# A change to a kernel

A Trainium2 kernel in Tile. Each change is traced through the code before it is run; then its result is given, and at the end why.

## The inputs

From the reference program:

~~~python
D_MODEL = 1024
BATCH = 1
SEQ = 1024
DEPTH = 2
HEAD_DIM = 64
ROT_DIM = HEAD_DIM // 4
ROPE_THETA = 500000.0
BLOCK = 128
NORM_EPS = 1e-6
RWKV_HEADS = 6
RWKV_WIDTH = RWKV_HEADS * HEAD_DIM
DECAY_RANK = 64
ICL_RANK = 64
GN_EPS = 64e-5
DECAY_SCALE = math.exp(-0.5)
DSA_HEADS = 4
DSA_WIDTH = DSA_HEADS * HEAD_DIM
IDX_HEADS = 8
IDX_DIM = 32
IDX_ROT_DIM = IDX_DIM // 4
DSA_TOPK = 256
DIL_WINDOWS = (128, 512, 2048)
DIL_RATES = (1, 4, 16)
DIL_GROUPS = 3
DIL_HEADS_PER_GROUP = 2
DIL_HEADS = DIL_GROUPS * DIL_HEADS_PER_GROUP
DIL_WIDTH = DIL_HEADS * HEAD_DIM
MIX_WIDTH = RWKV_WIDTH + DSA_WIDTH + DIL_WIDTH
PLE_DIM = 256
RWKV_COLS = (RWKV_WIDTH, RWKV_WIDTH, RWKV_WIDTH, RWKV_WIDTH, DECAY_RANK, ICL_RANK)
RWKV_IN_WIDTH = 4 * RWKV_WIDTH + DECAY_RANK + ICL_RANK
DSA_COLS = (DSA_WIDTH, HEAD_DIM, HEAD_DIM, IDX_HEADS * IDX_DIM, IDX_DIM, IDX_HEADS, DSA_WIDTH)
DSA_IN_WIDTH = 2 * DSA_WIDTH + 2 * HEAD_DIM + IDX_HEADS * IDX_DIM + IDX_DIM + IDX_HEADS
def setup_inputs(seed: int = 0) -> dict:
    key = jax.random.key(seed)
    ks = jax.random.split(key, 20)
    f32 = jnp.float32
    nrm = lambda kk, shape, scale: scale * jax.random.normal(kk, shape, f32)
    L = DEPTH
    return {
        'x': nrm(ks[0], (BATCH, SEQ, D_MODEL), 1.0),
        'p': nrm(ks[1], (DEPTH, BATCH, SEQ, PLE_DIM), 1.0),
        'norm_g': 1.0 + nrm(ks[2], (L, D_MODEL), 0.05),
        'w_in': nrm(ks[3], (L, D_MODEL, IN_COLS), D_MODEL ** -0.5),
        'tshift_mu': jax.random.uniform(ks[4], (L, RWKV_IN_WIDTH), f32),
        'rwkv_w0': jax.random.uniform(ks[5], (L, RWKV_WIDTH), f32, -6.0, 1.0),
        'rwkv_w_up': nrm(ks[6], (L, DECAY_RANK, RWKV_WIDTH), DECAY_RANK ** -0.5),
        'rwkv_a0': nrm(ks[7], (L, RWKV_WIDTH), 0.5),
        'rwkv_a_up': nrm(ks[8], (L, ICL_RANK, RWKV_WIDTH), ICL_RANK ** -0.5),
        'rwkv_k_k': 0.85 + nrm(ks[9], (L, RWKV_WIDTH), 0.05),
        'rwkv_k_a': 1.0 + nrm(ks[10], (L, RWKV_WIDTH), 0.05),
        'rwkv_r_k': nrm(ks[11], (L, RWKV_HEADS, HEAD_DIM), 0.1),
        'rwkv_ln_g': 1.0 + nrm(ks[12], (L, RWKV_WIDTH), 0.05),
        'rwkv_ln_b': nrm(ks[13], (L, RWKV_WIDTH), 0.01),
        'w_out': nrm(ks[14], (L, MIX_WIDTH, D_MODEL), 0.5 * MIX_WIDTH ** -0.5),
        'ple_norm_g': 1.0 + nrm(ks[15], (L, D_MODEL), 0.05),
        'ple_w_gate': nrm(ks[16], (L, D_MODEL, D_MODEL), D_MODEL ** -0.5),
        'ple_w_proj': nrm(ks[17], (L, PLE_DIM, D_MODEL), 0.5 * PLE_DIM ** -0.5),
        'final_norm_g': 1.0 + nrm(ks[18], (D_MODEL,), 0.05),
    }
def setup_inputs(seed=0):
    import zlib
    import numpy as np
    out = dict(_drawn_inputs(seed))
    spreads = {}
    factors = {'rwkv_w_up': 5.729,
     'rwkv_k_k': 18.848,
     'rwkv_k_a': 5.14,
     'rwkv_ln_g': 5.996,
     'rwkv_ln_b': 28.68,
     'ple_norm_g': 7.76}
    for name, (base, spread) in spreads.items():
        noise = np.random.default_rng([zlib.crc32(name.encode()), seed]).standard_normal(out[name].shape)
        drawn = base * np.exp(spread * noise) if base else spread * noise
        out[name] = __import__('jax').numpy.asarray(drawn.astype(out[name].dtype))
    for name, factor in factors.items():
        out[name] = (out[name] * factor).astype(out[name].dtype)
    return out
~~~

## The kernel

This version passes the check below. Parts that the changes do not touch are left out, as marked.

~~~python
import math
from contextlib import ExitStack, contextmanager
import numpy as np
import concourse.bass as bass
import concourse.tile as tile
from concourse import mybir
from concourse._compat import with_exitstack
F32 = mybir.dt.float32
F32R = mybir.dt.float32r
BF = mybir.dt.bfloat16
I32 = mybir.dt.int32
AF = mybir.ActivationFunctionType
OP = mybir.AluOpType
AX = mybir.AxisListType
PSUM = bass.MemoryType.PSUM
DRAM = bass.MemoryType.DRAM
SEQ = 1024
D = 1024
DEPTH = 2
NT = SEQ // 128
RATES = (1, 4, 8)
THETA = 500000.0
GN_EPS = 64e-5
# ... lines 24 to 29 stand in the diff
    j = np.arange(SEQ)
    return (j % n) * rate + j // n
def _const_layout():
    parts = []
    def add(name, arr):
        a = np.zeros((128, arr.shape[1]), np.float32)
        a[:arr.shape[0]] = arr
        parts.append((name, a))
    p = np.arange(128)
    add("ident", np.eye(128))
    def rope(order, half):
        inv = (THETA ** (-np.arange(half) / half)).astype(np.float32)
        ang = order.astype(np.float32)[:, None] * inv[None]
        c, s = np.cos(ang.astype(np.float64)), np.sin(ang.astype(np.float64))
        lay = lambda t: t.reshape(NT, 128, 2 * half).transpose(1, 0, 2).reshape(128, -1)
        return lay(np.concatenate([c, c], 1)), lay(np.concatenate([-s, s], 1))
    for g, r in enumerate(RATES):
# ... lines 47 to 49 left out
    c, s = rope(np.arange(SEQ), 4)
    add("ic", c)
    add("is", s)
    k = np.arange(128)
    own = k[None] <= p[:, None]
    add("m_prev", np.where(k[None] >= p[:, None], 0, NEG))
    add("m_own", np.where(own, 0, NEG))
    add("m_two", np.where(own & (k[None] % 2 == p[:, None] % 2), 0, NEG))
    add("m_idx", np.where(own, 0, FLOOR))
    s, t = (p % 64)[:, None], np.arange(64)[None]
    add("gmask", np.concatenate([s < t, s <= t], 1))
    add("bones", (p[:, None] // 64 == np.arange(2)[None]))
# ... lines 62 to 68 stand in the diff
        off += a.shape[1]
    return lay, np.concatenate([a for _, a in parts], 1).astype(np.float32)
LAYOUT, CONSTS = _const_layout()
@with_exitstack
def tile_kernel(ctx, tc, x, p, norm_g, w_in, tshift_mu, rwkv_w0, rwkv_w_up, rwkv_a0, rwkv_a_up, rwkv_k_k,
                rwkv_k_a, rwkv_r_k, rwkv_ln_g, rwkv_ln_b, w_out, ple_norm_g, ple_w_gate, ple_w_proj,
                final_norm_g, consts, out, dbg=None, depth=DEPTH, stop=None):
    nc = tc.nc
# ... lines 77 to 84 stand in the diff
    SP.dma_start(cst, consts)
    def C(name):
        o, n = LAYOUT[name]
        return cst[:, o:o + n]
    ident = C("ident")
    mhalf = cp.tile([128, 1], F32, name="mhalf")
    POOL.memset(mhalf, -0.5)
    def bank(tag, bufs, shape=None, name=None):
        return ps.tile(shape or [128, 512], F32, tag=tag, bufs=bufs, name=name or tag)
# ... lines 94 to 111 stand in the diff
        ACT.copy(H, src)
        DVE.tensor_tensor(L, src, H.bitcast(F32), OP.subtract)
    def rstd_of(dst, ss, scale, eps):
        POOL.tensor_scalar(dst, ss, scale, eps, OP.mult, OP.add)
        POOL.tensor_tensor(dst, dst, mhalf.to_broadcast(list(dst.shape)), OP.pow)
    PRM = {}
    _n = 0
    for nm, cnt in (("mu", 13), ("w0", 3), ("a0", 3), ("kk", 3), ("ka", 3), ("rk", 3), ("lg", 3), ("lb", 3)):
        PRM[nm] = (_n, cnt)
        _n += cnt
    def params(i):
        rows = cp.tile([_n, 128], F32, name="prows")
        srcs = dict(mu=tshift_mu[i], w0=rwkv_w0[i], a0=rwkv_a0[i], kk=rwkv_k_k[i], ka=rwkv_k_a[i],
                    rk=rwkv_r_k[i].rearrange("h d -> (h d)"), lg=rwkv_ln_g[i], lb=rwkv_ln_b[i])
        for nm, (o, cnt) in PRM.items():
            SP.dma_start(rows[o:o + cnt], srcs[nm].rearrange("(a b) -> a b", b=128))
        t = pst()
        PE.transpose(t[:, :_n], rows, ident[:_n, :_n])
        prm = cp.tile([128, 64], F32, name="prm")
        DVE.tensor_copy(prm[:, :_n], t[:, :_n])
        col = {nm: prm[:, o:o + cnt] for nm, (o, cnt) in PRM.items()}
# ... lines 133 to 137 left out
        DVE.tensor_scalar(col["c1"], col["ka"], -0.5, 1.0, OP.mult, OP.add)
        for nm in ("w0", "a0", "kk", "ka"):
            DVE.tensor_scalar(col[nm], col[nm], 0.5, None, OP.mult)
        return col
    yT = dp.tile([D, SEQ], F32, name="yT")
# ... lines 143 to 145 left out
    zr = dp.tile([1664, SEQ], F32, name="zr")
# ... lines 147 to 149 left out
        junk = np_.tile([128, D], BF, name="th", bufs=1)
        ss = np_.tile([128, 2], F32, name="ss", bufs=4)
        ACT.activation(junk, xt, AF.Square, accum_out=ss[:, 0:1])
# ... lines 153 to 160 left out
    def wload(wp, W, cols, rows=D):
# ... lines 162 to 183 left out
    def rope(wk, z, cs, sn, half):
        h = z.shape[2]
        cs = cs.rearrange("p (t o r) -> p t o r", t=NT, o=1)
        sn = sn.rearrange("p (t o r) -> p t o r", t=NT, o=1)
        bc = [128, NT, h, half]
        tmp = wk.tile([128, NT * 4 * 16], F32, name="th")[:, :NT * h * 2 * half]
        tmp = tmp.rearrange("p (t h r) -> p t h r", t=NT, h=h)
# ... lines 191 to 229 left out
        z = dz.tile([128, NT, 256], F32, name="zt", bufs=2)
# ... lines 231 to 239 left out
        z = dz.tile([128, NT, 256], F32, name="zt", bufs=2)
# ... lines 241 to 258 left out
        for nm in ("qS", "kS", "ikS", "iq", "v", "iw"):
# ... lines 260 to 302 left out
                junk = da.tile([128, SEQ], BF, name="bias")
# ... lines 304 to 319 left out
    def dsa_mask(ds, da, d):
# ... lines 321 to 329 left out
        for qb in range(2, NT):
# ... lines 331 to 338 left out
            bias = da.tile([128, SEQ], BF, name="bias")
# ... lines 340 to 348 left out
    def silu2(pool, g):
        n = g.shape[2]
        for t in range(0, NT, 512 // n):
            gg = g[:, t:t + 512 // n]
            th = pool.tile([128, 512 // n, n], F32, name="th")
            ACT.activation(th, gg, AF.Tanh, scale=0.5)
            DVE.scalar_tensor_tensor(gg, th, 1.0, gg, OP.add, OP.mult)
    def dsa_attend(i, da, d):
        qS, kS, v = d["qS"], d["kS"], d["v"]
        for qb in range(NT):
            n = (qb + 1) * 128
            qc = slice(qb * 128, n)
            bias = da.tile([128, SEQ], BF, name="bias", bufs=2)[:, :n]
            SP.dma_start(bias, biasd[qb])
            sg = da.tile([128, 256], F32, name="sg", bufs=2)
            SP.dma_start(sg, sgd[qc])
            st = da.tile([128, 4, 4], F32, name="st", bufs=2)
            o = pso()
            for h in range(4):
                b = psa().rearrange("p a b -> p (a b)")
                for c0 in range(0, n, 512):
                    kc = slice(c0, min(n, c0 + 512))
                    PE.matmul(b[:, kc], qS[:, h, qc], kS[:, 0, kc], start=True, stop=False)
                    PE.matmul(b[:, kc], qS[:64, h, qc], kS[:64, 1, kc], start=False, stop=True)
                pr = da.tile([128, SEQ], F32, name="pr", bufs=2)
                DVE.tensor_tensor_reduce(pr[:, :n], b[:, :n], bias, 1.0, FLOOR, OP.add, OP.max,
                                         accum_out=st[:, 0, h:h + 1])
                POOL.tensor_scalar(st[:, 1, h:h + 1], st[:, 0, h:h + 1], -0.125, None, OP.mult)
                ACT.activation(pr[:, :n], pr[:, :n], AF.Exp, bias=st[:, 1, h:h + 1], scale=0.125,
                               accum_out=st[:, 2, h:h + 1])
                for k0 in range(0, qb + 1, 4):
                    m = min(4, qb + 1 - k0)
                    t = psta()
                    for k in range(m):
                        PE.transpose(t[:, k * 128:(k + 1) * 128], pr[:, (k0 + k) * 128:(k0 + k + 1) * 128], ident)
                    pT = da.tile([128, 512], F32, name="pT", bufs=2)
                    ACT.copy(pT[:, :m * 128], t[:, :m * 128])
                    for k in range(m):
                        PE.matmul(o[:, h * 64:(h + 1) * 64], pT[:, k * 128:(k + 1) * 128], v[:, k0 + k],
# ... lines 388 to 394 stand in the diff
            DVE.tensor_tensor(y, y, sg, OP.mult)
# ... lines 396 to 402 stand in the diff
    def residues(T, rate):
        names = "abcd"[:len(T.shape) - 1]
        lhs = " ".join(names)
        return T.rearrange(f"{lhs} (i r) -> {lhs} r i", r=rate)
    def group_order(rate):
# ... lines 408 to 419 left out
    def dil_group(i, gi, wp, dl, HT, LT, g):
# ... lines 421 to 439 left out
        g["O", gi] = O = dl.tile([128, NT, 128], F32, name=f"O{gi}")
        for tt in range(NT):
# ... lines 442 to 444 left out
            lo = 0 if prev else 128
            kc = slice(tt * 128 - 128 + lo, tt * 128 + 128)
            om, _ = LAYOUT["m_prev"]
            mask = cst[:, om + lo:om + 256] if gi < 2 else C("m_two")
            b = psa()
            pr = dl.tile([128, 2, 256], F32, name="d2", bufs=3)
            nm = dl.tile([128, 2], F32, name="nm", bufs=2)
# ... lines 452 to 475 left out
    def dil_join(dl, g):
# ... lines 477 to 484 left out
        tmp = dl.tile([128, NT, 2], F32, name="jt")
# ... lines 486 to 489 left out
        ACT.activation(e, e, AF.Exp, scale=0.125)
# ... lines 491 to 497 left out
        for gi in range(3):
# ... lines 499 to 505 left out
            O = g["O", gi].rearrange("p t (h e) -> p t h e", h=2)
# ... lines 507 to 510 left out
            for j in range(2):
# ... lines 512 to 516 left out
                else:
                    ACT.copy(yv[:, j * 512 // n:(j + 1) * 512 // n], t.rearrange("p (r i) -> p r i", i=n))
            SP.dma_start(yT[(5 + gi) * 128:(6 + gi) * 128], y)
    def rwkv_z(i, wp, rz, HT, LT, col):
        for f2 in range(0, 13, 2):
            m = min(2, 13 - f2)
            w = wload(wp, w_in[i], [(RW + f2 * 128, m * 128)])
            for e in range(m):
                f = f2 + e
                fc = slice(e * 128, e * 128 + 128)
                z = rz.tile([128, SEQ], F32, name="q4", bufs=3)
                last = rz.tile([128, 1], F32, name="last", bufs=2)
                mu, mu1 = col["mu"][:, f:f + 1], col["mu1"][:, f:f + 1]
                for j in range(2):
                    c = slice(j * 512, j * 512 + 512)
                    b = psz()
                    mm3(b, [((w[k][0][:, fc], w[k][1][:, fc]), (HT[:, k, c], LT[:, k, c])) for k in range(8)])
                    ACT.activation(z[:, c], b, AF.Copy, scale=mu1)
                    DVE.scalar_tensor_tensor(z[:, j * 512 + 1:j * 512 + 512], b[:, :511], mu,
                                             z[:, j * 512 + 1:j * 512 + 512], OP.mult, OP.add)
                    if j == 0:
                        DVE.tensor_scalar(last, b[:, 511:512], mu, None, OP.mult)
                    else:
# ... lines 540 to 718 stand in the diff
        hrow = lambda h: slice(h % 2 * 64, h % 2 * 64 + 64)
        hcol = lambda h: slice(h * 64, h * 64 + 64)
        for c in range(4):
            e, cp_ = c % 2, c // 2
            s0, s1 = S
            br = slice(64 - 64 * e, 128 - 64 * e)
            sp = rk.tile([128, 3, 64], F32, name="sp", bufs=2)
            for h in range(2):
                POOL.tensor_tensor(sp[hrow(h)], s0[hrow(h), :, hrow(h)],
                                   PC[hrow(h), :, c:c + 1].to_broadcast([64, 3, 64]), OP.mult)
            b = psz()
            for pr in range(3):
                for h in (2 * pr, 2 * pr + 1):
                    PE.matmul(b[br, hcol(h)], G[:, e, cp_, h, :64], SV[:, cp_, e, hcol(h)], start=True, stop=False)
                    PE.matmul(b[br, hcol(h)], AR[:, pr, c, :64], s0[:, pr, hrow(h)], start=False, stop=True)
            rs = rk.tile([128, 384], F32, name="rs", bufs=2)
            ACT.copy(rs[br], b[br, :384])
            b = psz()
# ... lines 737 to 750 stand in the diff
                PE.matmul(o, s0[:, h // 2, hrow(h)], AR[:, h // 2, c, 64:], start=False, stop=True)
            ACT.copy(Y[:, :, c * 64:c * 64 + 64], b[:, :192].rearrange("p (r t) -> p r t", r=3))
# ... lines 753 to 773 stand in the diff
            yt = tw.tile([128, 8, 128], F32, name="hn", bufs=2)
            SP.dma_start(yt, yT[:, tk].rearrange("(k p) t -> p k t", p=128))
            split(HT[:, :, tk], LT[:, :, tk], yt)
        xb = tw.tile([128, NT, D], F32, name="xb")
        for tt in range(NT):
            SP.dma_start(xb[:, tt], src[tt * 128:tt * 128 + 128])
        gb = tw.tile([128, D], F32, name="gb")
        SP.dma_start(gb, ple_norm_g[i:i + 1].to_broadcast([128, D]))
        pH = tw.tile([128, 2, SEQ], F32R, name="pH")
        pL = tw.tile([128, 2, SEQ], F32R, name="pL")
        for n in range(4):
            cc = slice(n * 256, n * 256 + 256)
            w = wload(wp, w_out[i], [(n * 256, 256)])
            for tp in range(0, NT, 2):
                b = psz()
# ... lines 789 to 793 left out
                if n == 2:
                    for tt in (tp, tp + 1):
# ... lines 796 to 800 left out
                        tk = slice(tt * 128, tt * 128 + 128)
                        split(pH[:, :, tk], pL[:, :, tk], t[:, :256].rearrange("p (k t) -> p k t", k=2))
                if n == 3:
                    for tt in (tp, tp + 1):
                        norm_tile(tw, xb[:, tt], gb, HT, LT, slice(tt * 128, tt * 128 + 128))
        for n in range(4):
            cc = slice(n * 256, n * 256 + 256)
            wq = wload(wp, ple_w_proj[i], [(n * 256, 256)], rows=256)
            w = wload(wp, ple_w_gate[i], [(n * 256, 256)])
            for tp in range(0, NT, 2):
# ... lines 811 to 814 left out
                b = psz()
# ... lines 816 to 818 left out
                th = tw.tile([128, 512], F32, name="tg", bufs=2)
                ACT.activation(th, b, AF.Tanh, scale=0.5)
                DVE.scalar_tensor_tensor(th, th, 1.0, bp, OP.add, OP.mult)
                xx = xb[:, tp:tp + 2, cc]
                DVE.scalar_tensor_tensor(xx, th.rearrange("p (e c) -> p e c", e=2), 0.5, xx, OP.mult, OP.add)
# ... lines 824 to 829 stand in the diff
            e = min(gens, key=lambda e: (e[2] + 0.5) / e[1])
            e[2] += 1
            try:
                next(e[0])
                yield
            except StopIteration:
                gens.remove(e)
    def seq(*gens):
        for g in gens:
            yield from g
    def trace(g):
        for _ in g:
# ... lines 842 to 856 stand in the diff
                if i == 0:
                    tiles = ((tt, None) for tt in range(NT))
                else:
                    tiles = tail(i - 1, HT, LT, tw, wp, x if i == 1 else xres)
                for tt, xt in tiles:
                    tk = slice(tt * 128, tt * 128 + 128)
                    if xt is None:
                        xt = tw.tile([128, D], F32, name="xt", bufs=4)
                        SP.dma_start(xt, x[tk])
                    elif i < depth:
                        SP.dma_start(xres[tk], xt)
                    if i < depth:
                        norm_tile(tw, xt, gb, HT, LT, tk)
                        continue
                    junk = tw.tile([128, D], BF, name="th", bufs=1)
                    ss = tw.tile([128, 2], F32, name="ss", bufs=4)
                    ACT.activation(junk, xt, AF.Square, accum_out=ss[:, 0:1])
                    rstd_of(ss[:, 1:2], ss[:, 0:1], 1.0 / D, 1e-6)
                    DVE.scalar_tensor_tensor(xt, xt, ss[:, 1:2], gb, OP.mult, OP.mult)
                    SP.dma_start(out[tk], xt)
            if i == depth:
                return
            with psum_phase(2):
                col = params(i)
# ... lines 881 to 891 stand in the diff
                SP.dma_start(sgd.rearrange("(t p) c -> p t c", p=128), sg)
                trace(merge((zs, 13 + 3 * 10), (seq(dsa_select(sp_, zp, d), dsa_mask(ds, zp, d)), 31 + 6)))
                dil_join(zp, g)
# ... lines 895 to 902 stand in the diff
            S = [rk.tile([128, 3, 128], F32, name=f"S{j}") for j in range(2)]
# ... lines 904 to 913 stand in the diff
            return
_INS = ["x", "p", "norm_g", "w_in", "tshift_mu", "rwkv_w0", "rwkv_w_up", "rwkv_a0", "rwkv_a_up", "rwkv_k_k",
        "rwkv_k_a", "rwkv_r_k", "rwkv_ln_g", "rwkv_ln_b", "w_out", "ple_norm_g", "ple_w_gate", "ple_w_proj",
        "final_norm_g"]
def kernel(**inputs):
    import concourse.bacc as bacc
    from concourse.bass_utils import run_bass_kernel_spmd
    nc = bacc.Bacc("TRN2", target_bir_lowering=False, num_devices=1)
    arrays, args = {}, []
    for name in _INS + ["consts"]:
        a = np.ascontiguousarray(CONSTS if name == "consts" else inputs[name])
        arrays[f"in_{name}_dram"] = a
        args.append(nc.dram_tensor(f"in_{name}_dram", a.shape, mybir.dt.from_np(a.dtype), kind="ExternalInput").ap())
    args.append(nc.dram_tensor("out_0_dram", (1, SEQ, D), F32, kind="ExternalOutput").ap())
    with tile.TileContext(nc) as tc:
        tile_kernel(tc, *args)
    r = run_bass_kernel_spmd(nc, [arrays], core_ids=[0])
    return r.results[0]["out_0_dram"]
~~~

## The check

Each version is built for the chip and then run in the instruction-level simulator with its race detector on. The run must end, and the outputs must be finite and agree with the reference within bounds. A version can fail by a data race, a semaphore race, a deadlock, NaN or inf, wrong values, a read of memory that it has not written, or a refusal by the build. The simulator fills memory that was never written with NaN and refuses most reads of bytes that still belong to an earlier tile. Tile gives a tile its slot at its first write; tiles of one tag take their slots in the order in which the code first writes them, while other ready work may be reordered; a deadlock over slots is found when the kernel is built.

## Change 1, to the kernel above

~~~diff
--- before.py
+++ after.py
@@ -24,6 +24,7 @@
 DECAY = math.exp(-0.5)
 NEG = -1e30
 FLOOR = -3e38
+SPLIT = 6
 RW, DS, DL = 0, 1664, 2600
 def _token_order(rate):
     n = SEQ // rate
@@ -62,7 +63,7 @@
     same = p[:, None] // 64 == k[None] // 64
     add("bsum", same)
     add("cmat", np.eye(128) - same / 64.0)
-    add("reset", np.repeat((np.arange(512) % 64 > 0)[None], 128, 0))
+    add("reset", np.repeat((np.arange(768) % 64 > 0)[None], 128, 0))
     off, lay = 0, {}
     for name, a in parts:
         lay[name] = (off, a.shape[1])
@@ -77,8 +78,8 @@
     PE, ACT, DVE, POOL, SP = nc.tensor, nc.scalar, nc.vector, nc.gpsimd, nc.sync
     dbg = dbg or (lambda name, ap: None)
     x, out = x[0], out[0]
-    cp = ctx.enter_context(tc.tile_pool(name="cp", bufs=1))
-    ps = ctx.enter_context(tc.tile_pool(name="ps", bufs=1, space=PSUM))
+    cp = ctx.enter_context(tc.tile_pool(name="cp", bufs=1, reuse_waits="tile"))
+    ps = ctx.enter_context(tc.tile_pool(name="ps", bufs=1, space=PSUM, reuse_waits="tile"))
     ph = [None, 0]
     dp = ctx.enter_context(tc.tile_pool(name="dp", bufs=1, space=DRAM))
     cst = cp.tile([128, CONSTS.shape[1]], F32, name="cst")
@@ -94,18 +95,16 @@
     def psz():
         return bank("z", 2)
     def pst():
-        return ph[0].tile([128, 512], F32, name="t", bufs=ph[1])
+        return ph[0].tile([128, 512], F32, name="t", bufs=2)
     def psta():
         return ph[0].tile([128, 512], F32, name="ta", bufs=1)
     @contextmanager
     def psum_phase(wide):
-        with tc.tile_pool(name="ph", bufs=1, space=PSUM) as pool:
+        with tc.tile_pool(name="ph", bufs=1, space=PSUM, reuse_waits="tile") as pool:
             ph[:] = pool, wide
             yield
     def psa():
         return ph[0].tile([128, 2, 512], F32, name="a", bufs=ph[1])
-    def psr():
-        return ph[0].tile([128, 512], F32, name="r", bufs=1)
     def pso():
         return ph[0].tile([128, 512], F32, name="o", bufs=1)
     def split(H, L, src):
@@ -388,7 +387,7 @@
                                   start=k0 + k == 0, stop=k0 + k == qb)
                 yield
             DVE.reciprocal(st[:, 3], st[:, 2])
-            y = da.tile([128, 256], F32, name="y", bufs=2)
+            y = da.tile([128, 256], F32, name="y")
             DVE.scalar_tensor_tensor(y.rearrange("p (h e) -> p h e", h=4), o[:, :256].rearrange("p (h e) -> p h e", h=4),
                                      0.5, st[:, 3].rearrange("p (h o) -> p h o", o=1).to_broadcast([128, 4, 64]),
                                      OP.mult, OP.mult)
@@ -396,7 +395,7 @@
             t = psta()
             for j in range(2):
                 PE.transpose(t[:, j * 128:(j + 1) * 128], y[:, j * 128:(j + 1) * 128], ident)
-            yt = da.tile([128, 256], F32, name="yt", bufs=2)
+            yt = da.tile([128, 256], F32, name="yt")
             ACT.copy(yt, t[:, :256])
             SP.dma_start(yT[3 * 128:5 * 128, qc].rearrange("(j p) t -> p j t", p=128),
                          yt.rearrange("p (j t) -> p j t", j=2))
@@ -540,179 +539,192 @@
                         POOL.tensor_tensor(z[:, 512:513], z[:, 512:513], last, OP.add)
                 SP.dma_start(zr[f * 128:f * 128 + 128], z)
                 yield
-    def rwkv_prep(i, hf, rk, R, col, lora):
-        tc0 = hf * 256
+    def rwkv_prep(hf, rk, R, col, lora):
+        tk = slice(hf * 256, hf * 256 + 256)
+        PC = R["PC"] = rk.tile([128, 3, 4], F32, name="PC", bufs=3)
+        AR = R["AR"] = rk.tile([128, 3, 4, 128], F32, name="AR", bufs=2)
+        BK = R["BK"] = rk.tile([128, 3, 2, 256], F32, name="BK")
+        t2 = R["t2"] = rk.tile([128, 3, 256], F32, name="t2", bufs=2)
+        sg = R["sg"] = rk.tile([128, 3, 256], F32, name="sg", bufs=2)
+        wide = lambda: rk.tile([128, 3, 256], F32, name="w2", bufs=6)
+        one = lambda nm, pr: col[nm][:, pr:pr + 1]
+        ch = lambda t: t.rearrange("p r (c s) -> p r c s", s=64)
+        wa = rk.tile([128, 256], F32, name="wa")
+        SP.dma_start(wa, zr[1536:1664, tk])
+        k, r, g, v = (rk.tile([128, 3, 256], F32, name="z" + nm) for nm in "krgv")
+        R["v"] = v
+        for j, t in ((1, k), (0, r), (2, v), (3, g)):
+            SP.dma_start(t, zr[j * 384:j * 384 + 384, tk].rearrange("(r p) t -> p r t", p=128))
+        ACT.activation(wa[:64], wa[:64], AF.Tanh)
+        def product(lhsT, rhs, use):
+            t = pst(), pst()
+            for pr in range(3):
+                o = t[pr // 2][:, pr % 2 * 256:pr % 2 * 256 + 256]
+                PE.matmul(o, lhsT(pr), rhs(pr), start=True, stop=True)
+            for pr in range(3):
+                use(pr, t[pr // 2][:, pr % 2 * 256:pr % 2 * 256 + 256])
+        fc = lambda pr: slice(pr * 128, pr * 128 + 128)
+        x1, ta, cum, P, iP = wide(), wide(), wide(), wide(), wide()
+        product(lambda pr: lora[:64, fc(pr)], lambda pr: wa[:64],
+                lambda pr, b: ACT.activation(x1[:, pr], b, AF.Tanh, scale=0.5, bias=one("w0", pr)))
+        DVE.tensor_scalar(x1, x1, 1.0, None, OP.add)
+        fl = lambda t: t.rearrange("p r t -> p (r t)")
+        DVE.tensor_tensor_scan(fl(cum), C("reset"), fl(x1), 0.0, OP.mult, OP.add)
+        yield
+        product(lambda pr: lora[64:, fc(pr)], lambda pr: wa[64:],
+                lambda pr, b: ACT.activation(ta[:, pr], b, AF.Tanh, scale=0.5, bias=one("a0", pr)))
+        sq = wide()
+        for pr in range(3):
+            ACT.activation(sq[:, pr], k[:, pr], AF.Square, scale=one("kk", pr))
+        inv = headsum_rstd(rk, sq, 4.0, 1e-24, OP.max)
+        ACT.activation(P, cum, AF.Exp, scale=-0.5 * DECAY)
+        ACT.activation(iP, cum, AF.Exp, scale=0.5 * DECAY)
+        POOL.tensor_copy(PC, ch(P)[:, :, :, 63])
+        yield
+        ke, kh = wide(), wide()
+        for pr in range(3):
+            DVE.tensor_scalar(ke[:, pr], ta[:, pr], one("ka", pr), one("c1", pr), OP.mult, OP.add)
+        DVE.tensor_tensor(ke, ke, k, OP.mult)
+        for pr in range(3):
+            DVE.scalar_tensor_tensor(kh[:, pr], k[:, pr], one("kk", pr), inv(pr), OP.mult, OP.mult)
+        yield
+        DVE.scalar_tensor_tensor(AR[:, :, :, 1:64], ch(kh)[:, :, :, 1:], -2.0, ch(P)[:, :, :, :63], OP.mult, OP.mult)
+        POOL.tensor_scalar(AR[:, :, :, 0], ch(kh)[:, :, :, 0], -2.0, None, OP.mult)
+        DVE.tensor_tensor(AR[:, :, :, 64:], ch(r), ch(P), OP.mult)
+        DVE.scalar_tensor_tensor(kh, ta, 1.0, kh, OP.add, OP.mult)
+        pair = lambda t: t.rearrange("p r (c s) -> p r c s", s=128)
+        DVE.tensor_tensor(BK[:, :, :, 64:192], pair(kh), pair(iP), OP.mult)
+        for e in range(2):
+            half = lambda t: pair(t)[:, :, :, e * 64:e * 64 + 64]
+            POOL.tensor_tensor(BK[:, :, :, e * 192:e * 192 + 64], half(ke), half(iP), OP.mult)
+        yield
+        for pr in range(3):
+            DVE.scalar_tensor_tensor(ke[:, pr], ke[:, pr], one("rk", pr), r[:, pr], OP.mult, OP.mult)
+        product(lambda pr: C("bsum"), lambda pr: ke[:, pr],
+                lambda pr, b: DVE.tensor_tensor(t2[:, pr], b, v[:, pr], OP.mult))
+        ACT.activation(sg, g, AF.Tanh, scale=0.5)
+        DVE.scalar_tensor_tensor(sg, sg, 1.0, g, OP.add, OP.mult)
+        yield
+    def rwkv_cross(rk, R):
+        v, BK, AR = R["v"], R["BK"], R["AR"]
         G = R["G"] = rk.tile([128, 2, 2, 6, 128], F32, name="G", bufs=2)
-        AR = R["AR"] = rk.tile([128, 3, 4, 128], F32, name="AR", bufs=2)
         BKt = R["BKt"] = rk.tile([128, 4, 3, 128], F32, name="BKt", bufs=2)
         SV = R["SV"] = rk.tile([128, 2, 2, 384], F32, name="SV", bufs=2)
         POOL.memset(SV[:64, :, 1], 0.0)
         POOL.memset(SV[64:, :, 0], 0.0)
-        PC = R["PC"] = rk.tile([128, 3, 4], F32, name="PC", bufs=2)
-        wa = rk.tile([128, 256], F32, name="w2", bufs=8)
-        SP.dma_start(wa, zr[1536:1664, tc0:tc0 + 256])
-        ACT.activation(wa[:64], wa[:64], AF.Tanh)
         gm = C("gmask").rearrange("p (a b c) -> p a b c", a=1, b=1).to_broadcast([128, 2, 2, 128])
-        ch = lambda t: t.rearrange("p (c s) -> p c s", s=64)
         for pr in range(3):
-            fc = slice(pr * 128, pr * 128 + 128)
-            one = lambda nm: col[nm][:, pr:pr + 1]
-            zt = {}
-            for j, nm in enumerate("rkvg"):
-                zt[nm] = rk.tile([128, 256], F32, name="z" + nm, bufs=1)
-                SP.dma_start(zt[nm], zr[j * 384 + pr * 128:j * 384 + pr * 128 + 128, tc0:tc0 + 256])
-            r, k, v, g = (zt[nm] for nm in "rkvg")
-            b = psz()[:, :256]
-            PE.matmul(b, lora[:64, fc], wa[:64], start=True, stop=True)
-            cum = rk.tile([128, 256], F32, name="w2", bufs=8)
-            x1 = rk.tile([128, 256], F32, name="w2", bufs=8)
-            ACT.activation(x1, b, AF.Tanh, scale=0.5, bias=one("w0"))
-            DVE.tensor_scalar(x1, x1, 1.0, None, OP.add)
-            DVE.tensor_tensor_scan(cum, C("reset")[:, :256], x1, 0.0, OP.mult, OP.add)
-            P = rk.tile([128, 256], F32, name="w2", bufs=8)
-            iP = rk.tile([128, 256], F32, name="w2", bufs=8)
-            ACT.activation(P, cum, AF.Exp, scale=-0.5 * DECAY)
-            ACT.activation(iP, cum, AF.Exp, scale=0.5 * DECAY)
-            POOL.tensor_copy(PC[:, pr], ch(P)[:, :, 63])
-            yield
-            b = psz()[:, :256]
-            PE.matmul(b, lora[64:, fc], wa[64:], start=True, stop=True)
-            ta = rk.tile([128, 256], F32, name="w2", bufs=8)
-            ACT.activation(ta, b, AF.Tanh, scale=0.5, bias=one("a0"))
-            ke = rk.tile([128, 256], F32, name="w2", bufs=8)
-            DVE.tensor_scalar(ke, ta, one("ka"), one("c1"), OP.mult, OP.add)
-            DVE.tensor_tensor(ke, ke, k, OP.mult)
-            sq = rk.tile([128, 256], F32, name="w2", bufs=8)
-            ACT.activation(sq, k, AF.Square, scale=one("kk"))
-            inv = headsum_rstd(rk, sq, 4.0, 1e-24, OP.max)
-            kh = rk.tile([128, 256], F32, name="w2", bufs=8)
-            DVE.scalar_tensor_tensor(kh, k, one("kk"), inv, OP.mult, OP.mult)
-            yield
-            a_ = AR[:, pr, :, :64]
-            DVE.scalar_tensor_tensor(a_[:, :, 1:], ch(kh)[:, :, 1:], -2.0, ch(P)[:, :, :63], OP.mult, OP.mult)
-            POOL.tensor_scalar(a_[:, :, 0], ch(kh)[:, :, 0], -2.0, None, OP.mult)
-            DVE.tensor_tensor(AR[:, pr, :, 64:], ch(r), ch(P), OP.mult)
-            DVE.scalar_tensor_tensor(kh, ta, 1.0, kh, OP.add, OP.mult)
-            BK = rk.tile([128, 2, 256], F32, name="BK")
-            pair = lambda t: t.rearrange("p (c s) -> p c s", s=128)
-            DVE.tensor_tensor(BK[:, :, 64:192], pair(kh), pair(iP), OP.mult)
-            for e in range(2):
-                half = lambda t: pair(t)[:, :, e * 64:e * 64 + 64]
-                POOL.tensor_tensor(BK[:, :, e * 192:e * 192 + 64], half(ke), half(iP), OP.mult)
-            yield
-            DVE.scalar_tensor_tensor(ke, ke, one("rk"), r, OP.mult, OP.mult)
-            b = psz()[:, :256]
-            PE.matmul(b, C("bsum"), ke, start=True, stop=True)
-            t2 = R["t2", pr] = rk.tile([128, 256], F32, name=f"t2{pr}", bufs=2)
-            DVE.tensor_tensor(t2, b, v, OP.mult)
-            th = rk.tile([128, 256], F32, name="w2", bufs=8)
-            ACT.activation(th, g, AF.Tanh, scale=0.5)
-            sg = R["sg", pr] = rk.tile([128, 256], F32, name=f"sg{pr}", bufs=2)
-            DVE.scalar_tensor_tensor(sg, th, 1.0, g, OP.add, OP.mult)
-            yield
-            t = pst()[:, :256]
-            for c in range(2):
-                PE.transpose(t[:, c * 128:c * 128 + 128], v[:, c * 128:c * 128 + 128], ident)
-            t = t.rearrange("p (c f) -> p c f", c=2)
             for e in range(2):
                 h = slice(e * 64, e * 64 + 64)
-                ACT.copy(SV[h, :, e, fc], t[h])
-            t = pst()
-            for c in range(4):
-                PE.transpose(t[:, c * 128:c * 128 + 128], BK[:, c // 2, c % 2 * 128:c % 2 * 128 + 128], ident)
-            ACT.copy(BKt[:, :, pr], t.rearrange("p (c f) -> p c f", c=4))
-            yield
-            for e in range(2):
-                h = slice(e * 64, e * 64 + 64)
-                b = psz()
+                b = pst()
                 for c in range(4):
-                    PE.matmul(b[:, c * 128:c * 128 + 128], BK[h, c // 2, c % 2 * 128:c % 2 * 128 + 128],
+                    PE.matmul(b[:, c * 128:c * 128 + 128], BK[h, pr, c // 2, c % 2 * 128:c % 2 * 128 + 128],
                               AR[h, pr, c], start=True, stop=True)
                 DVE.tensor_tensor(G[:, :, :, 2 * pr + e].rearrange("p a c f -> p c a f"),
                                   b.rearrange("p (c a f) -> p c a f", c=2, a=2), gm, OP.mult)
             yield
+        for pr in range(3):
+            t = pst()
+            for c in range(4):
+                PE.transpose(t[:, c * 128:c * 128 + 128], BK[:, pr, c // 2, c % 2 * 128:c % 2 * 128 + 128], ident)
+            ACT.copy(BKt[:, :, pr], t.rearrange("p (c f) -> p c f", c=4))
+        for c in range(2):
+            t = pst()
+            for pr in range(3):
+                PE.transpose(t[:, pr * 128:pr * 128 + 128], v[:, pr, c * 128:c * 128 + 128], ident)
+            for e in range(2):
+                h = slice(e * 64, e * 64 + 64)
+                ACT.copy(SV[h, c, e], t[h, :384])
+        yield
     def headsum_rstd(rk, sq, scale, low, op):
-        s = psr()
+        s = pst()
         for c in range(2):
-            PE.matmul(s[:, 2 * c:2 * c + 2], sq[:, c * 128:c * 128 + 128], C("bones"), start=True, stop=True)
-        st = rk.tile([128, 4], F32, name="hst", bufs=2)
-        DVE.tensor_scalar(st, s[:, :4], scale, low, OP.mult, op)
-        POOL.tensor_tensor(st, st, mhalf.to_broadcast([128, 4]), OP.pow)
-        bc = rk.tile([128, 4, 64], F32, name="w2", bufs=8)
-        POOL.tensor_copy(bc, st.rearrange("p (c o) -> p c o", o=1).to_broadcast([128, 4, 64]))
-        t = pst()[:, :256]
-        for c in range(2):
-            PE.transpose(t[:, c * 128:c * 128 + 128], bc[:, 2 * c:2 * c + 2].rearrange("p h e -> p (h e)"), ident)
-        return t
-    def rwkv_inverse(hf, rk, R):
+            for pr in range(3):
+                o = (c * 3 + pr) * 2
+                PE.matmul(s[:, o:o + 2], sq[:, pr, c * 128:c * 128 + 128], C("bones"), start=True, stop=True)
+        st = rk.tile([128, 12], F32, name="hst", bufs=2)
+        DVE.tensor_scalar(st, s[:, :12], scale, low, OP.mult, op)
+        POOL.tensor_tensor(st, st, mhalf.to_broadcast([128, 12]), OP.pow)
+        bc = rk.tile([128, 12, 64], F32, name="bc")
+        POOL.tensor_copy(bc, st.rearrange("p (c o) -> p c o", o=1).to_broadcast([128, 12, 64]))
+        t = pst(), pst()
+        for pr in range(3):
+            for c in range(2):
+                o = pr % 2 * 256 + c * 128
+                i0 = (c * 3 + pr) * 2
+                PE.transpose(t[pr // 2][:, o:o + 128], bc[:, i0:i0 + 2].rearrange("p h e -> p (h e)"), ident)
+        return lambda pr: t[pr // 2][:, pr % 2 * 256:pr % 2 * 256 + 256]
+    def rwkv_inverse(hf, rk, R, AT):
         G = R["G"]
         base = lambda e: 64 - 64 * e
-        blk, blx, blt = (dp.tile([4, 12, 32, 32], F32, name=n, bufs=2) for n in ("blk", "blx", "blt"))
-        for e in range(2):
-            for u in range(2):
+        blk = dp.tile([2, 2, 12, 32, 32], F32, name="blk", bufs=2)
+        blx = dp.tile([2, 2, 12, 32, 16], F32, name="blx", bufs=2)
+        blt = dp.tile([2, 2, 2, 12, 16, 32], F32, name="blt", bufs=2)
+        for u in range(2):
+            for e in range(2):
                 rows = slice(base(e) + 32 * u, base(e) + 32 * u + 32)
-                SP.dma_start(blk[2 * e + u].rearrange("q s t -> s q t"),
+                SP.dma_start(blk[u, e].rearrange("q s t -> s q t"),
                              G[rows, e, :, :, 32 * u:32 * u + 32].rearrange("s c h t -> s (c h) t"))
-        AT = rk.tile([48, 32, 32], F32, name="w4", bufs=4)
-        X = rk.tile([48, 32, 32], F32, name="w4", bufs=4)
-        SP.dma_start(AT, blk.rearrange("g q s t -> (g q) s t"))
+        for par in range(2):
+            SP.dma_start(AT[64 * par:64 * par + 48], blk.rearrange("u e q s t -> (u e q) s t"))
+        X = rk.tile([112, 16, 32], F32, name="X")
         yield
         POOL.memset(X, 0.0)
-        POOL.memset(X.rearrange("p t s -> p (t s)")[:, ::33], 1.0)
-        tmps = [rk.tile([48, 32, 32], F32, name="w4", bufs=4) for _ in range(2)]
+        POOL.memset(X[:64].rearrange("p i t -> p (i t)")[:, ::34], 1.0)
+        POOL.memset(X[64:].rearrange("p i t -> p (i t)")[:, 1::34], 1.0)
+        tmps = [rk.tile([112, 16, 32], F32, name=f"xt{k}") for k in range(2)]
         for j in range(31):
-            for eng, tmp, c0, c1 in ((DVE, tmps[0], 0, min(j + 1, 8)), (POOL, tmps[1], 8, j + 1)):
+            for eng, tmp, c0, c1 in ((DVE, tmps[0], 0, min(j // 2 + 1, SPLIT)), (POOL, tmps[1], SPLIT, j // 2 + 1)):
                 n, m = 31 - j, c1 - c0
                 if m <= 0:
                     continue
-                tm = tmp.rearrange("p t s -> p (t s)")[:, :n * m].rearrange("p (t s) -> p t s", s=m)
-                eng.tensor_tensor(tm, AT[:, j, j + 1:].rearrange("p (t o) -> p t o", o=1).to_broadcast([48, n, m]),
-                                  X[:, j:j + 1, c0:c1].to_broadcast([48, n, m]), OP.mult)
-                eng.tensor_tensor(X[:, j + 1:, c0:c1], X[:, j + 1:, c0:c1], tm, OP.add)
+                tm = tmp.rearrange("p i t -> p (i t)")[:, :n * m].rearrange("p (i t) -> p i t", i=m)
+                eng.tensor_tensor(tm, AT[:, j:j + 1, j + 1:].to_broadcast([112, m, n]),
+                                  X[:, c0:c1, j:j + 1].to_broadcast([112, m, n]), OP.mult)
+                eng.tensor_tensor(X[:, c0:c1, j + 1:], X[:, c0:c1, j + 1:], tm, OP.add)
             if j % 8 == 7:
                 yield
-        tmp = tmps[0]
-        DVE.tensor_copy(tmp, X.rearrange("p t s -> p s t"))
-        SP.dma_start(blx.rearrange("g q s t -> (g q) s t"), X)
-        SP.dma_start(blt.rearrange("g q s t -> (g q) s t"), tmp)
+        Xn = tmps[0].rearrange("p i t -> p (i t)").rearrange("p (t i) -> p t i", i=16)
+        DVE.tensor_copy(Xn, X.rearrange("p i t -> p t i"))
         TT = R["TT"] = rk.tile([128, 2, 6, 64], F32, name="TT", bufs=2)
-        XA = rk.tile([128, 2, 6, 32], F32, name="XA")
-        T1 = rk.tile([128, 2, 6, 32], F32, name="T1")
-        rd = lambda t, g: t[g].rearrange("q s t -> s q t")
+        XA = rk.tile([128, 12, 2, 16], F32, name="XA")
         fl = lambda t: t.rearrange("s c h t -> s (c h) t")
+        for par in range(2):
+            SP.dma_start(blt[par].rearrange("u e q i t -> (u e q) i t"), X[64 * par:64 * par + 48])
+            SP.dma_start(blx[par].rearrange("e q t i -> (e q) t i"), Xn[64 * par:64 * par + 24])
         for e in range(2):
             lo = slice(base(e), base(e) + 32)
             hi = slice(base(e) + 32, base(e) + 64)
-            SP.dma_start(fl(XA[lo]), rd(blx, 2 * e))
-            SP.dma_start(fl(TT[lo, :, :, :32]), rd(blt, 2 * e))
-            SP.dma_start(fl(TT[hi, :, :, 32:]), rd(blt, 2 * e + 1))
+            for par in range(2):
+                SP.dma_start(XA[lo, :, par], blx[par, e].rearrange("q t i -> t q i"))
+                SP.dma_start(fl(TT[lo.start + par:lo.stop:2, :, :, :32]), blt[par, 0, e].rearrange("q i t -> i q t"))
+                SP.dma_start(fl(TT[hi.start + par:hi.stop:2, :, :, 32:]), blt[par, 1, e].rearrange("q i t -> i q t"))
             POOL.memset(TT[hi, :, :, :32], 0.0)
         yield
-        for cp2 in range(1):
-            cs = slice(2 * cp2, 2 * cp2 + 2)
-            b = pst()[:, :384].rearrange("p (c h s) -> p c h s", c=2, h=6)
-            for c in range(2):
-                for h in range(6):
-                    for e in range(2):
-                        lo = slice(base(e), base(e) + 32)
-                        hi = slice(base(e) + 32, base(e) + 64)
-                        cp_ = 2 * cp2 + c
-                        PE.matmul(b[hi, c, h], G[lo, e, cp_, h, 32:64], XA[lo, cp_, h], start=True, stop=True)
-            for e in range(2):
-                hi = slice(base(e) + 32, base(e) + 64)
-                ACT.copy(T1[hi, cs], b[hi])
-            b = pst()[:, :384].rearrange("p (c h s) -> p c h s", c=2, h=6)
-            for c in range(2):
-                for h in range(6):
-                    for e in range(2):
-                        lo = slice(base(e), base(e) + 32)
-                        hi = slice(base(e) + 32, base(e) + 64)
-                        cp_ = 2 * cp2 + c
-                        PE.matmul(b[lo, c, h], T1[hi, cp_, h], TT[hi, cp_, h, 32:], start=True, stop=True)
-            for e in range(2):
-                lo = slice(base(e), base(e) + 32)
-                ACT.copy(TT[lo, cs, :, 32:], b[lo])
-            yield
+        R["XA"] = XA
+    def rwkv_merge(rk, R):
+        G, TT, XA = R["G"], R["TT"], R["XA"]
+        base = lambda e: 64 - 64 * e
+        lo = lambda e: slice(base(e), base(e) + 32)
+        hi = lambda e: slice(base(e) + 32, base(e) + 64)
+        T1 = rk.tile([128, 2, 6, 32], F32, name="T1")
+        b = psz()[:, :384].rearrange("p (c h s) -> p c h s", c=2, h=6)
+        for c in range(2):
+            for h in range(6):
+                for e in range(2):
+                    PE.matmul(b[hi(e), c, h], G[lo(e), e, c, h, 32:64],
+                              XA[lo(e), c * 6 + h].rearrange("p a i -> p (a i)"), start=True, stop=True)
+        for e in range(2):
+            ACT.copy(T1[hi(e)].rearrange("p c h (i a) -> p (c h) i a", a=2),
+                     b[hi(e)].rearrange("p c h (a i) -> p (c h) i a", a=2))
+        b = psz()[:, :384].rearrange("p (c h s) -> p c h s", c=2, h=6)
+        for c in range(2):
+            for h in range(6):
+                for e in range(2):
+                    PE.matmul(b[lo(e), c, h], T1[hi(e), c, h], TT[hi(e), c, h, 32:], start=True, stop=True)
+        for e in range(2):
+            ACT.copy(TT[lo(e), :, :, 32:], b[lo(e)])
+        yield
     def rwkv_chain(hf, rk, R, S):
         G, AR, BKt, SV, PC, TT = (R[n] for n in ("G", "AR", "BKt", "SV", "PC", "TT"))
         Y = R["Y"] = rk.tile([128, 3, 256], F32, name="Y", bufs=2)
@@ -737,14 +749,14 @@
             for h in range(6):
                 PE.matmul(b[br, hcol(h)], TT[br, cp_, h], rs[br, hcol(h)], start=True, stop=True)
             ACT.copy(SV[br, cp_, e], b[br, :384])
-            b = psr()
+            b = psz()
             for h in range(6):
                 PE.matmul(b[hrow(h), h // 2 * 64:h // 2 * 64 + 64], BKt[:, c, h // 2, hrow(h)],
                           SV[:, cp_, e, hcol(h)], start=True, stop=True)
             for h in range(6):
                 DVE.scalar_tensor_tensor(s1[hrow(h), h // 2, hrow(h)], b[hrow(h), h // 2 * 64:h // 2 * 64 + 64],
                                          PC[hrow(h), h // 2, c:c + 1], sp[hrow(h), h // 2], OP.mult, OP.add)
-            b = psr()
+            b = psz()
             for h in range(6):
                 o = b[hrow(h), h // 2 * 64:h // 2 * 64 + 64]
                 PE.matmul(o, SV[:, cp_, e, hcol(h)], G[:, e, cp_, h, 64:], start=True, stop=False)
@@ -753,21 +765,23 @@
             S.reverse()
             yield
     def rwkv_out(hf, rk, R, col):
+        dv = rk.tile([128, 3, 256], F32, name="dv")
+        sq = R["Y"]
         for pr in range(3):
-            one = lambda nm: col[nm][:, pr:pr + 1]
-            b = psz()[:, :256]
+            b = pst()[:, :256]
             PE.matmul(b, C("cmat"), R["Y"][:, pr], start=True, stop=True)
-            dv = rk.tile([128, 256], F32, name="w2", bufs=8)
-            sq = rk.tile([128, 256], F32, name="w2", bufs=8)
-            ACT.copy(dv, b)
-            ACT.activation(sq, b, AF.Square)
-            inv = headsum_rstd(rk, sq, 1.0 / 64, GN_EPS, OP.add)
-            DVE.tensor_tensor(dv, dv, inv, OP.mult)
-            DVE.tensor_scalar(dv, dv, one("lg"), one("lb"), OP.mult, OP.add)
-            POOL.tensor_tensor(dv, dv, R["t2", pr], OP.add)
-            DVE.scalar_tensor_tensor(dv, dv, 0.5, R["sg", pr], OP.mult, OP.mult)
-            SP.dma_start(yT[pr * 128:pr * 128 + 128, hf * 256:hf * 256 + 256], dv)
-            yield
+            ACT.copy(dv[:, pr], b)
+        yield
+        POOL.tensor_tensor(sq, dv, dv, OP.mult)
+        inv = headsum_rstd(rk, sq, 1.0 / 64, GN_EPS, OP.add)
+        for pr in range(3):
+            DVE.tensor_tensor(dv[:, pr], dv[:, pr], inv(pr), OP.mult)
+            DVE.tensor_scalar(dv[:, pr], dv[:, pr], col["lg"][:, pr:pr + 1], col["lb"][:, pr:pr + 1], OP.mult, OP.add)
+        yield
+        POOL.tensor_tensor(dv, dv, R["t2"], OP.add)
+        DVE.scalar_tensor_tensor(dv, dv, 0.5, R["sg"], OP.mult, OP.mult)
+        SP.dma_start(yT[:384, hf * 256:hf * 256 + 256].rearrange("(r p) t -> p r t", p=128), dv)
+        yield
     def tail(i, HT, LT, tw, wp, src):
         for h in range(NT):
             tk = slice(h * 128, h * 128 + 128)
@@ -824,6 +838,14 @@
                 if n == 3:
                     yield tp, xb[:, tp]
                     yield tp + 1, xb[:, tp + 1]
+    def urgent(g, ahead):
+        while True:
+            with tc.high_priority(ahead):
+                try:
+                    next(g)
+                except StopIteration:
+                    return
+            yield
     def merge(*gens):
         gens = [[g, n, 0] for g, n in gens]
         while gens:
@@ -842,15 +864,15 @@
             pass
     for i in range(depth + 1):
         ds_ = ExitStack()
-        ds = ds_.enter_context(tc.tile_pool(name="ds", bufs=1)) if i < depth else None
+        ds = ds_.enter_context(tc.tile_pool(name="ds", bufs=1, reuse_waits="tile")) if i < depth else None
         with ExitStack() as act:
-            hp = act.enter_context(tc.tile_pool(name="hp", bufs=1))
-            wp = act.enter_context(tc.tile_pool(name="wp", bufs=1))
+            hp = act.enter_context(tc.tile_pool(name="hp", bufs=1, reuse_waits="tile"))
+            wp = act.enter_context(tc.tile_pool(name="wp", bufs=1, reuse_waits="tile"))
             HT = hp.tile([128, 8, SEQ], F32R, name="HT")
             LT = hp.tile([128, 8, SEQ], F32R, name="LT")
             with ExitStack() as cur:
                 cur.enter_context(psum_phase(2))
-                tw = cur.enter_context(tc.tile_pool(name="tw", bufs=1))
+                tw = cur.enter_context(tc.tile_pool(name="tw", bufs=1, reuse_waits="tile"))
                 gb = tw.tile([128, D], F32, name="gbn")
                 SP.dma_start(gb, norm_g[i:i + 1].to_broadcast([128, D]) if i < depth else
                              final_norm_g.rearrange("(o d) -> o d", o=1).to_broadcast([128, D]))
@@ -881,11 +903,11 @@
             dbg("HT", HT.bitcast(F32))
             with ExitStack() as cur:
                 cur.enter_context(psum_phase(2))
-                sp_ = cur.enter_context(tc.tile_pool(name="sp", bufs=1))
-                with tc.tile_pool(name="dz", bufs=1) as dz:
+                sp_ = cur.enter_context(tc.tile_pool(name="sp", bufs=1, reuse_waits="tile"))
+                with tc.tile_pool(name="dz", bufs=1, reuse_waits="tile") as dz:
                     d = dsa_z(i, wp, ds, dz, HT, LT)
                     trace(dsa_index(sp_, dz, d))
-                zp = cur.enter_context(tc.tile_pool(name="zp", bufs=1))
+                zp = cur.enter_context(tc.tile_pool(name="zp", bufs=1, reuse_waits="tile"))
                 g = {}
                 zs = seq(rwkv_z(i, wp, zp, HT, LT, col), *[dil_group(i, gi, wp, zp, HT, LT, g) for gi in range(3)])
                 sg = gate_token(wp, zp, w_in[i], [(DS + 680, 256)], HT, LT, natural, "vg", 1)
@@ -895,8 +917,8 @@
                 dbg("zr", zr)
         with ExitStack() as cur:
             cur.enter_context(psum_phase(1))
-            rk = cur.enter_context(tc.tile_pool(name="rk", bufs=1))
-            da = cur.enter_context(tc.tile_pool(name="da", bufs=1))
+            rk = cur.enter_context(tc.tile_pool(name="rk", bufs=1, reuse_waits="tile"))
+            da = cur.enter_context(tc.tile_pool(name="da", bufs=1, reuse_waits="tile"))
             lora = rk.tile([128, 384], F32, name="lora")
             SP.dma_start(lora[:64], rwkv_w_up[i])
             SP.dma_start(lora[64:], rwkv_a_up[i])
@@ -904,10 +926,20 @@
             for s_ in S:
                 POOL.memset(s_, 0.0)
             Rs = [{} for _ in range(4)]
-            before = lambda q: seq(rwkv_prep(i, q, rk, Rs[q], col, lora), rwkv_inverse(q, rk, Rs[q]))
-            after = lambda q: seq(rwkv_chain(q, rk, Rs[q], S), rwkv_out(q, rk, Rs[q], col))
-            rw = seq(before(0), *[merge((after(q), 7), (before(q + 1), 24)) for q in range(3)], after(3))
-            trace(merge((rw, 24 * 4 + 7 * 4), (dsa_attend(i, da, d), 32)))
+            AT = rk.tile([112, 32, 32], F32, name="AT")
+            POOL.memset(AT[32:64], 0.0)
+            E = lambda q: urgent(rwkv_prep(q, rk, Rs[q], col, lora), 1000)
+            P = lambda q: urgent(rwkv_cross(rk, Rs[q]), 2000)
+            V = lambda q: urgent(rwkv_inverse(q, rk, Rs[q], AT), 3000)
+            M = lambda q: urgent(rwkv_merge(rk, Rs[q]), 4000)
+            K = lambda q: urgent(rwkv_chain(q, rk, Rs[q], S), 4000)
+            O = lambda q: urgent(rwkv_out(q, rk, Rs[q], col), 1000)
+            rw = seq(E(0), P(0), merge((V(0), 5), (seq(E(1), P(1)), 9)), M(0),
+                     merge((K(0), 4), (seq(V(1), E(2)), 10)), M(1),
+                     merge((K(1), 4), (seq(P(2), V(2), E(3), O(0)), 17)), M(2),
+                     merge((K(2), 4), (seq(P(3), V(3), O(1)), 12)), M(3),
+                     merge((K(3), 4), (O(2), 3)), O(3))
+            trace(merge((rw, 100), (dsa_attend(i, da, d), 32)))
             dbg("yT", yT)
         ds_.close()
         if stop == "mix":
~~~

### Trace

1. Hunks in order.
- `SPLIT = 6` is a new constant, and the `reset` constant grows from 512 to 768 columns.
- `reuse_waits="tile"` is added to every SBUF pool and both PSUM pools.
- `pst` now always has 2 slots, and `psr` (tag `r`) goes.
- `y` and `yt` in `dsa_attend` drop to one slot each.
- `rwkv_prep` handles three pairs at once, and `rwkv_cross` takes over G, BKt and SV.
- `headsum_rstd` uses `t` three times and returns a lambda.
- `rwkv_inverse` uses 112 partitions split by column parity. `rwkv_merge` is new, on tag `z`.
- `rwkv_chain` uses `psz` where it used `psr`. `rwkv_out` is rewritten on `pst`.
- `urgent` is new.
- The driver gets a shared `AT`, six lambdas and a new merge order.

2. PSUM in `psum_phase(1)`: z 2, t 2, a one slot of two banks, ta 1, o 1, for a sum of 8 banks. The old sum was 2+1+2+1+1+1 = 8. With `psum_phase(2)`, z 2, t 2 and a 4 also give 8. No `psr()` call remains in the printed lines. The PSUM count closes.

3. SBUF: `rk` holds roughly 152,816 bytes per partition now. The widths of `ds` tiles and of some constants are in left-out lines, so the total cannot be formed and nothing rests on it. What `reuse_waits` does in the builder is likewise not shown.

4. Inverse, values. `X` is [112,16,32] with column s = 2i+par. Unit positions: 32i+2i+par = 34i+par, which the slices `[::34]` and `[:, 1::34]` hit for i = 0..15 (last 510 and 511, inside 512).
- j=0: DVE has c0=0, c1=1, n=31. POOL has 6..1, so it is skipped.
- j=15: c1 = 8, DVE takes 0..6 and POOL 6..8, n=16.
- j=30: c1 = 16, DVE 0..6, POOL 6..16, n=1.

For par 1 and even j, the column i=j/2 has s=j+1. Its X at t=j is still 0, so the extra product adds 0. The result is right.

5. Unwritten rows? The engines read all 112 partitions. Rows 48 to 63 of `AT` come from `POOL.memset(AT[32:64], 0.0)`, of `X` from the full memset. The DMA rows are 0 to 47 and 64 to 111. All are covered, and `Xn` copies the same 112 rows.

6. DRAM round trip. `blk[u, e]` flattened as (u e q) gives 48 rows, and rows 0 to 23 are u=0, which is what `Xn[64 * par:64 * par + 24]` sends to `blx[par]`. TT's rows `lo.start + par:lo.stop:2` are 16 partitions, matching i of `blt[par, 0, e]`. XA keeps columns as (par, i). In `rwkv_merge` the copy `"p c h (a i) -> p (c h) i a"` into `"p c h (i a)"` puts them back as 2i+a. Layout closes. The Trainium skill's SBUF page requires a one-row step in dim 0 for compute operands; these stepped slices are DMA operands only.

7. Step counts: prep 5 yields, cross 3+1 = 4, inverse 1+3+1 = 5, chain 4, out 3. These agree with 9, 10, 17, 12. So the driver's merge order is as written, and slot lifetimes can be walked through it.

8. `w2`, six slots. First writes: x1, cum, ta, sq, P, iP, ke, kh. By ke, x1 (scan), sq (headsum matmuls) and cum (both Exp) have their last readers behind them. The peak live set fits. `BK` and `zv` have one slot. Each is next written in E(q+1), after P(q) in every line of the driver. These close.

9. `AR`, two slots. E(2) runs inside `merge((K(0), 4), (seq(V(1), E(2)), 10))`. The picks are s1, K1, s2, s3, s4, K2, s5, s6, K3, s7, s8, s9, K4, s10. E(2) writes AR in its fourth stage, s9, ahead of K4, which still reads AR(0). Does K4 depend on anything behind AR(2)? Its tags are `sp`, `rs`, `z`, and none is used by E(2). K4 is ready work and may be scheduled ahead of the waiting write, so AR(0) is released. It stalls but does not lock.

10. `t2`, two slots: `t2 = R["t2"] = rk.tile([128, 3, 256], F32, name="t2", bufs=2)`. First write in stage 5 of prep, in `DVE.tensor_tensor(t2[:, pr], b, v[:, pr], OP.mult)`. The only later reader is `POOL.tensor_tensor(dv, dv, R["t2"], OP.add)` in `rwkv_out`. By the driver:
- E(0) takes slot one, E(1) takes slot two.
- E(2) stage 5 (s10 in the K(0) merge) needs a third.
- E(3) needs a fourth.
- O(0), the first that can release any, comes after E(3): `seq(P(2), V(2), E(3), O(0))`.

So t2(2) waits for O(0), which the code traces later. Can O(0) be moved ahead, as K4 could in step 9?

11. O(0) starts with `b = pst()[:, :256]` and `PE.matmul(b, C("cmat"), R["Y"][:, pr], ...)`, tag `t`, two slots. In E(2) stage 5, `product` has taken `t = pst(), pst()`: pairs 0 and 1 write the first, pair 2 the second. Those matmuls need only `ke` and `bsum`, so they run. Their tiles are released only by the three DVE reads that write t2(2), and those wait for a t2 slot. Both `t` slots are thus held.

Even with a free slot, tag `t` is first written in code order, and between E(2) and O(0) stand all the `t` tiles of P(2) and E(3). O(0) cannot get its bank.

The cycle: t2(2) waits for O(0)'s read of t2(0). O(0) waits for a `t` slot. The `t` slots wait for t2(2)'s write. High priority does not break it, because O(0)'s `t` comes later in tag order.

12. Is another release of t2(0) possible? `R["t2"]` is read nowhere else, and the q=0 tile belongs to `Rs[0]`, used by O(0) alone. `sg` has the same two slots, is written in the same stage and is read only by `rwkv_out`, so it repeats the shortage. `PC` has three, and K(0) releases it before E(3), so it is not part of the cycle.

13. Remaining operands: `scalar_tensor_tensor(kh[:, pr], k[:, pr], one("kk", pr), inv(pr), ...)` has one PSUM tensor input, within the PSUM page's limit of one for VectorE. POOL's new operands are all SBUF. The scan has 768 columns on each side. `inv` is held across a yield, but only the same generator uses tag `t` at that time.

14. Weighing: values, shapes and the PSUM budget hold. The two-slot `t2` with O(0) after E(3) is a cycle on every schedule that keeps tag order, so the forecast is a slot deadlock found when the kernel is built. The lesser risk is SBUF space, which the printed lines cannot total.

Verdict before the run: it deadlocks (chance of passing: 6 in 100).

### Result

The version deadlocked.

~~~text
DeadlockException: Deadlock detected!
Tile zg_6741 (needed by I-6746, InstDMACopy from kernel.py::557) is waiting for a slot of tag 'zg' (without tag= or offset=, a tile's tag is its name) of pool 'rk' (bufs=1); all of that tag's slots are held by zg_6051.
Tile sg_6046 (needed by I-6273, InstActivation from kernel.py::605) is waiting for a slot of tag 'sg' (without tag= or offset=, a tile's tag is its name) of pool 'rk' (bufs=2); all of that tag's slots are held by sg_5106, sg_5314.
Tile zv_6742 (needed by I-6745, InstDMACopy from kernel.py::557) is waiting for a slot of tag 'zv' (without tag= or offset=, a tile's tag is its name) of pool 'rk' (bufs=1); all of that tag's slots are held by zv_6052.
Tile t2_6045 (needed by I-6270, InstTensorTensor from kernel.py::604) is waiting for a slot of tag 't2' (without tag= or offset=, a tile's tag is its name) of pool 'rk' (bufs=2); all of that tag's slots are held by t2_5105, t2_5313.
Tile X_7401 (needed by I-7402, InstMemset from kernel.py::672) is waiting for a slot of tag 'X' (without tag= or offset=, a tile's tag is its name) of pool 'rk' (bufs=1); all of that tag's slots are held by X_6516.
Tile t_6369 (needed by I-6370, InstMatmult from kernel.py::621) is waiting for a slot of tag 't' (without tag= or offset=, a tile's tag is its name) of pool 'ph' (bufs=2); all of that tag's slots are held by t_6265, t_6266.
If the tiles on a line above must be live at the same time, raise bufs= for their tag or give some of them another tag.
  line 960, in kernel: with tile.TileContext(nc) as tc:
~~~

## Trying a fix

Steps 10 to 12 found it: `t2_6045` and `sg_6046` wait behind two held slots, `t_6369` behind `t_6265` and `t_6266`. The repair must place O(0) before E(2), O(1) before E(3); three slots alone leave E(3) short, and SBUF room is unproven.

~~~diff
--- before.py
+++ after.py
@@ -936,7 +936,7 @@
             O = lambda q: urgent(rwkv_out(q, rk, Rs[q], col), 1000)
             rw = seq(E(0), P(0), merge((V(0), 5), (seq(E(1), P(1)), 9)), M(0),
-                     merge((K(0), 4), (seq(V(1), E(2)), 10)), M(1),
-                     merge((K(1), 4), (seq(P(2), V(2), E(3), O(0)), 17)), M(2),
-                     merge((K(2), 4), (seq(P(3), V(3), O(1)), 12)), M(3),
+                     merge((K(0), 4), (V(1), 5)), M(1),
+                     merge((K(1), 4), (seq(O(0), E(2), P(2), V(2)), 17)), M(2),
+                     merge((K(2), 4), (seq(O(1), E(3), P(3), V(3)), 17)), M(3),
                      merge((K(3), 4), (O(2), 3)), O(3))
             trace(merge((rw, 100), (dsa_attend(i, da, d), 32)))
~~~

O(0) now takes its `t` banks before E(2), needs only finished K(0), and frees `t2` and `sg`; O(1) does so for E(3). `AR`, `G`, `TT` and `Y` then find a slot whose last reader precedes. No tile grows. The remaining risk is what the deadlock hid: a value or race in the parity inverse. The slot walk closes, so a pass is likelier. Chance of passing: 77 in 100.

The patched version passed the check.

The pass bears out that the order was the fault and that the parity inverse and SBUF space hid no second one; it was not run on a chip. The patch cures the fault for the check, giving up E(2) beside K(0) and E(3) beside K(1). "must place O(0) before E(2)" is too strong: by count, three slots with O(0) ahead of E(3) serve too. "needs only finished K(0)": O(0) also reads E(0)'s `t2` and `sg`.

## Why change 1 failed

The rule is Tile's, given with the check: a first write waits for a free slot of its tag, and tiles of one tag are first written in code order. The passing kernel also had two slots for each `t2{pr}` and `sg{pr}`. There `merge((after(q), 7), (before(q + 1), 24))` traces `rwkv_out` of q to its end before q + 2 is prepared, so two slots were enough.

On a chip. The build stops while the instructions are being ordered, so no program exists and nothing reaches a chip.

The trace in hindsight. The forecast was right, and steps 10 and 11 decided it. One clause of step 12 is false: `sg` is not read only by `rwkv_out`, since `DVE.scalar_tensor_tensor(sg, sg, 1.0, g, OP.add, OP.mult)` in `rwkv_prep` reads it too. The slot count does not change.

Step 9's conclusion fits the message, which lists no `AR` line. The patched version traces E(2) after K(0), so its run does not test that conclusion.

Step 3 left SBUF space open because widths are left out. The patched version changes no tile and passed, so space was no second fault.

To carry over. When a change prepares blocks further ahead, count for each tile carried from producer to consumer how many are first written, in code order, before the last read of the oldest one, and compare with its slots. Where the count is larger, check whether that last reader needs a tile of a tag, here PSUM `t`, whose slots the stalled producer holds or in which a stalled tile comes first in code order.
